# A change to a kernel

A Trainium2 kernel in raw Bass. Each change is traced through the code before it is run; then its result is given, and at the end why.

## The inputs

From the reference program:

~~~python
D_MODEL = 1024
BATCH = 1
SEQ = 512
DEPTH = 1
HEAD_DIM = 64
FOX_HEADS = 8
FOX_W = FOX_HEADS * HEAD_DIM
CONV_WIDTH = 512
CONV_K = 3
NSA_HEADS = 8
NSA_KV_GROUPS = 2
NSA_W = NSA_HEADS * HEAD_DIM
NSA_KV_W = NSA_KV_GROUPS * HEAD_DIM
CMP_LEN = 32
CMP_STRIDE = 16
SEL_LEN = 64
SEL_TOP = 16
WIN = 512
Q_BLOCK = 128
D_FF = 2816
FFN_CONV_K = 3
N_BRANCH = 3
EPS = 1e-6
NEG_INF = -1e30
FORCE_BONUS = 1e4
IN_SIZES = (D_MODEL, D_MODEL, D_MODEL,
            FOX_W, FOX_W, FOX_W, FOX_HEADS,
            CONV_WIDTH, CONV_WIDTH, CONV_WIDTH,
            NSA_W,
            NSA_KV_W, NSA_KV_W,
            NSA_KV_W, NSA_KV_W,
            NSA_KV_W, NSA_KV_W,
            NSA_HEADS * 3)
IN_DIM = sum(IN_SIZES)
FOX_F_OFFSET = 3 * D_MODEL + 3 * FOX_W
kernel_name = 'hybrid_fox_shortconv_nsa_block'
~~~

The reference program's inputs, by name, type and shape:

~~~text
x: float32 [1, 512, 1024]
norm_mix_g: float32 [1, 1024]
w_in: float32 [1, 1024, 7456]
b_in: float32 [1, 7456]
cmp_pe_k: float32 [1, 32, 64]
cmp_w1_k: float32 [1, 2048, 64]
cmp_w2_k: float32 [1, 64, 64]
cmp_pe_v: float32 [1, 32, 64]
cmp_w1_v: float32 [1, 2048, 64]
cmp_w2_v: float32 [1, 64, 64]
sc_conv_w: float32 [1, 3, 512]
w_br_a: float32 [1, 512, 1024]
w_br_b: float32 [1, 512, 1024]
w_br_c: float32 [1, 512, 1024]
w_o: float32 [1, 1024, 1024]
norm_ffn_g: float32 [1, 1024]
w_up: float32 [1, 1024, 5632]
ffn_conv_w: float32 [1, 3, 2816]
w_down: float32 [1, 2816, 1024]
norm_final_g: float32 [1024]
~~~

## The kernel

This version passes the check below. Parts that the changes do not touch are left out, as marked.

~~~python
import concourse.bass as bass
from concourse import mybir
from contextlib import ExitStack
D_MODEL = 1024
SEQ = 512
HEAD_DIM = 64
FOX_HEADS = 8
NSA_HEADS = 8
BR_W = 512
D_FF = 2816
CMP_LEN = 32
CMP_STRIDE = 16
EPS = 1e-6
NEG = -8e30
SCALE = HEAD_DIM ** -0.5
P128 = 128
KT = D_MODEL // P128
QT = SEQ // P128
FT = D_FF // P128
PAIRS = FOX_HEADS // 2
CH = KT * P128
O_GA, O_GB, O_GC = 0, D_MODEL, 2 * D_MODEL
O_FQ = 3 * D_MODEL
O_FK = O_FQ + BR_W
O_FV = O_FK + BR_W
O_FF = O_FV + BR_W
O_CB = O_FF + FOX_HEADS
O_CC = O_CB + BR_W
O_CX = O_CC + BR_W
O_NQ = O_CX + BR_W
O_KC = O_NQ + BR_W
O_VC, O_KS, O_VS, O_KW, O_VW = (O_KC + P128 * n for n in range(1, 6))
O_NG = O_VW + P128
C_GATE = 0
C_FQ, C_FK = 24, 28
C_CB, C_CC, C_CX = 32, 36, 40
# ... lines 37 to 43 left out
C_PEV = 3 * FT
# ... lines 45 to 65 left out
N_BLK = SEQ // CMP_STRIDE
CZ_W = 2 * N_BLK + 2
HALF_R = CMP_STRIDE // 2
P_LEN = [P128 * (i + 1) for i in range(QT)]
P_OFF = [0, 128, 384, 768]
P_ALL = sum(P_LEN)
T_LEN = [SEQ - P128 * j for j in range(QT)]
T_OFF = [0, 512, 1024, 896]
def hybrid_block(nc, x, norm_mix_g, w_in, b_in, cmp_pe_k, cmp_w1_k, cmp_w2_k, cmp_pe_v, cmp_w1_v,
                 cmp_w2_v, sc_conv_w, w_br_a, w_br_b, w_br_c, w_o, norm_ffn_g, w_up, ffn_conv_w,
                 w_down, norm_final_g, out):
    F = mybir.dt.float32
    R = mybir.dt.float32r
# ... lines 79 to 85 left out
    with ExitStack() as ctx:
        def sb(name, shape, dt=F, scope=ctx):
            return scope.enter_context(nc.sbuf_tensor(name, shape, dt))
        def sem(name):
            return ctx.enter_context(nc.semaphore(name))
        raw = sb("raw", [P128, 2, CH])
        w_hi = sb("w_hi", [P128, 2, CH], R)
        w_lo = sb("w_lo", [P128, 2, CH], R)
        with ExitStack() as s:
            y_out = sb("y_out", [P128, QT, D_MODEL], F, s)
            last_raw = sb("last_raw", [P128, D_MODEL], F, s)
            last_hi = sb("last_hi", [P128, D_MODEL], R, s)
            last_lo = sb("last_lo", [P128, D_MODEL], R, s)
        h_hi = sb("h_hi", [P128, KT, SEQ], R)
        h_lo = sb("h_lo", [P128, KT, SEQ], R)
        ident = sb("ident", [P128, P128])
        ones = sb("ones", [P128, P128])
        cols1 = sb("cols1", [P128, N_COLS1])
        cols2 = sb("cols2", [P128, N_COLS2])
# ... lines 105 to 118 left out
        br_hi = sb("br_hi", [P128, 2 * PAIRS, SEQ], R)
        br_lo = sb("br_lo", [P128, 2 * PAIRS, SEQ], R)
        att = ExitStack()
        q_hi = sb("q_hi", [P128, SEQ], R, att)
        q_lo = sb("q_lo", [P128, SEQ], R, att)
        nk_hi = sb("nk_hi", [P128, 4, SEQ], R, att)
        nk_lo = sb("nk_lo", [P128, 4, SEQ], R, att)
        vn = sb("vn", [P128, 2, 2, QT, P128], R, att)
# ... lines 127 to 134 left out
        pt_lo = sb("pt_lo", [P128, 2, P_ALL], R, att)
        pt_hi = sb("pt_hi", [P128, 2, P_ALL], R, att)
        mx2 = sb("mx2", [P128, 2, QT, 2], F, att)
        mx = sb("mx", [P128, 2, QT], F, att)
        neg_mx = sb("neg_mx", [P128, 2, QT], F, att)
        p_sum = sb("p_sum", [P128, 2, QT], F, att)
        p_inv = sb("p_inv", [P128, 2, QT], F, att)
# ... lines 142 to 157 stand in the diff
        hid_b = sb("hid_b", [HEAD_DIM, 2], F, att)
        hid_k = sb("hid_k", [HEAD_DIM, 2 * N_BLK], F, att)
        alibi = sb("alibi", [P128, 2, SEQ], F, att)
        pad_att = sb("pad_att", [P128, 16], F, att)
        with ExitStack() as s:
            fv_hi = sb("fv_hi", [P128, QT, BR_W], R, s)
            fv_lo = sb("fv_lo", [P128, QT, BR_W], R, s)
            vp = sb("vp", [P128, 2, QT, P128], R, s)
            k_hi = sb("k_hi", [P128, SEQ], R, s)
            k_lo = sb("k_lo", [P128, SEQ], R, s)
# ... lines 168 to 173 left out
            conv_u = sb("conv_u", [P128, SEQ], F, s)
            lg_t = sb("lg_t", [P128, QT, V2_W - V2_V], F, s)
            vb = sb("vb", [P128, BR_W + V2_W], F, s)
# ... lines 177 to 183 stand in the diff
            c_hi = sb("c_hi", [P128, PAIRS, SEQ], R, s)
            c_lo = sb("c_lo", [P128, PAIRS, SEQ], R, s)
            g_a = sb("g_a", [P128, SEQ], F, s)
# ... lines 187 to 189 left out
        att.close()
# ... lines 191 to 194 left out
        act_hi = sb("act_hi", [P128, FT, SEQ], R, ffn)
        act_lo = sb("act_lo", [P128, FT, SEQ], R, ffn)
# ... lines 197 to 204 left out
        S = [ctx.enter_context(nc.psum_tensor(f"s_bank{n}", [P128, SEQ], F)) for n in range(5)]
        O = ctx.enter_context(nc.psum_tensor("o_bank", [P128, SEQ], F))
        Z = [ctx.enter_context(nc.psum_tensor(f"z_bank{n}", [P128, SEQ], F)) for n in range(2)]
        banks = [*S, O, *Z]
# ... lines 209 to 218 left out
        consts = sem("consts")
# ... lines 220 to 233 left out
        vf_ready = sem("vf_ready"); vf_hi = sem("vf_hi"); vf_lo = sem("vf_lo")
        v2_ready = sem("v2_ready"); v2_hi = sem("v2_hi"); v2_lo = sem("v2_lo")
        q_hi_done = sem("q_hi_done"); k_hi_done = sem("k_hi_done"); nk_hi_done = sem("nk_hi_done")
# ... lines 237 to 243 stand in the diff
        exp_done = sem("exp_done")
        inv_ready = sem("inv_ready")
        normed = sem("normed")
# ... lines 247 to 254 left out
        gelu_done = sem("gelu_done")
        cmp_done = sem("cmp_done"); cmp_hi = sem("cmp_hi"); cmp_lo = sem("cmp_lo")
        c_scored = sem("c_scored"); c_step = sem("c_step"); c_exp = sem("c_exp")
        c_ready = sem("c_ready"); c_t = sem("c_t"); c_t_hi = sem("c_t_hi"); c_t_lo = sem("c_t_lo")
# ... lines 259 to 266 left out
        down_done = sem("down_done"); x2_turned = sem("x2_turned"); x2_kept = sem("x2_kept")
        last_loaded = sem("last_loaded"); last_hi_done = sem("last_hi_done"); last_lo_done = sem("last_lo_done")
        y_added = sem("y_added"); y_sqd = sem("y_sqd"); y_ms = sem("y_ms"); y_sqrt = sem("y_sqrt"); y_rs = sem("y_rs")
# ... lines 270 to 278 stand in the diff
            if b < 4:
                return tile[:, b // 2, SEQ * (b % 2):SEQ * (b % 2) + SEQ], S[b][:, :]
            return tile[:, :, 2 * SEQ:P_ALL], S[4][:, :].rearrange("p (a q) -> p a q", a=2)
# ... lines 282 to 285 left out
        def load_v2_part(queue, n, logits):
            k0, k1 = V2_K[n]
            to = raw[:, n % 2, 0:V2_W * (k1 - k0)].rearrange("p (k m) -> p k m", m=V2_W)
            if logits:
                cols, done = ((V2_V, O_FF, FOX_HEADS), (V2_V + FOX_HEADS, O_NG, 3 * NSA_HEADS)), lg_loaded[n]
            else:
                cols, done = ((0, O_VS, P128), (P128, O_VW, P128)), raw_loaded[n % 2]
            for c, o, m in cols:
                queue.dma_start(to[:, :, c:c + m], w_k[:, k0:k1, o:o + m]).then_inc(done, 16)
        @block.sync
        def _(sp):
# ... lines 297 to 301 left out
            def load8(n, slot, src, col):
                raw_free(n)
                for h in range(2):
                    sp.dma_start(view(slot, KT)[:, 4 * h:4 * h + 4, :],
                                 src[:, 4 * h:4 * h + 4, ds(col, P128)]).then_inc(raw_loaded[slot], 16)
            def load_nq(n, slot, t):
                raw_free(n)
                for g in range(2):
                    sp.dma_start(view(slot, KT)[:, :, 64 * g:64 * g + 64],
                                 w_k[:, :, ds(O_NQ + 256 * g + HEAD_DIM * t, HEAD_DIM)]).then_inc(raw_loaded[slot], 16)
# ... lines 312 to 318 left out
            rows = [(0, 32, b_in[O_GA:O_FV]), (C_CB, 12, b_in[O_CB:O_NQ]),
# ... lines 320 to 327 left out
            for c, n, src in rows:
                sp.dma_start(rows1[c:c + n, :], src.rearrange("(r m) -> r m", m=P128)).then_inc(rows_loaded, 16)
            for g in range(2):
                sp.dma_start(rows1[C_NQ:C_NQ + PAIRS, 64 * g:64 * g + 64],
                             b_in[O_NQ + 256 * g:O_NQ + 256 * g + 256].rearrange("(r m) -> r m", m=HEAD_DIM)) \
                    .then_inc(rows_loaded, 16)
            sp.dma_start(rows1[C_PEK:C_PEK + CMP_LEN, 0:HEAD_DIM], cmp_pe_k[0]).then_inc(rows_loaded, 16)
            sp.dma_start(rows2[C_PEV:C_PEV + CMP_LEN, 0:HEAD_DIM], cmp_pe_v[0]).then_inc(rows_loaded, 16)
            sp.dma_start(rows2[0:C_PEV, :], ffn_conv_w[0].rearrange("k (r m) -> (k r) m", m=P128)).then_inc(rows_loaded, 16)
# ... lines 337 to 434 left out
            sp.dma_start(g_out[:, :], norm_final_g.rearrange("(a n) -> a n", a=1).to_broadcast([P128, D_MODEL])).then_inc(g_loaded, 16)
            out_v = out[0].rearrange("(t p) n -> p t n", p=P128)
            for t in range(QT):
                for h, done in enumerate((y_low, y_high)):
                    sp.wait_ge(done, t + 1)
                    cols = slice(BR_W * h, BR_W * h + BR_W)
                    sp.dma_start(out_v[:, t, cols], y_out[:, t, cols]).then_inc(y_stored, 16)
            sp.wait_ge(y_stored, 32 * QT)
        @block.gpsimd
        def _(pool):
            def split_lo(slot, n, wide=CH):
                pool.wait_ge(hi_split, n + 1)
                pool.tensor_tensor(w_lo[:, slot, 0:wide], raw[:, slot, 0:wide], w_hi[:, slot, 0:wide].bitcast(F), ALU.subtract) \
                    .then_inc(lo_split, 1)
            pool.memset(rows1[:, HEAD_DIM:P128], 0.0).then_inc(rows_zero, 1)
            pool.memset(rows2[:, HEAD_DIM:P128], 0.0).then_inc(rows_zero, 1)
            pool.memset(ident[:, :], 0.0).then_inc(consts, 1)
            pool.memset(ones[:, :], 1.0).then_inc(consts, 1)
            pool.wait_ge(consts, 1)
            pool.affine_select(out=ident[:, :], in_=ident[:, :], compare_op=ALU.not_equal, fill=1.0,
                               base=0, pattern=[[-1, P128]], channel_multiplier=1).then_inc(consts, 1)
            pool.memset(tri[:, :], 0.0).then_inc(consts, 1)
            pool.memset(f_one[:, :], 1.0).then_inc(consts, 1)
            pool.memset(c_mask[:, :, :, :], 1.0).then_inc(consts, 1)
            pool.iota(c_bias[:, :, :, :], [[-P128, QT], [0, 2], [CMP_STRIDE, CMP_LEN]], base=CMP_LEN - 1,
                      channel_multiplier=-1, allow_small_or_imprecise_dtypes=True).then_inc(consts, 1)
            pool.wait_ge(consts, 7)
            pool.affine_select(out=tri[:, :], in_=tri[:, :], compare_op=ALU.is_ge, fill=NEG,
                               base=0, pattern=[[-1, P128]], channel_multiplier=1).then_inc(consts, 1)
            pool.affine_select(out=c_mask[:, :, :, :], in_=c_mask[:, :, :, :], compare_op=ALU.is_ge, fill=0.0,
                               base=1 - CMP_LEN, pattern=[[P128, QT], [0, 2], [-CMP_STRIDE, CMP_LEN]],
                               channel_multiplier=1).then_inc(consts, 1)
            for a in range(2):
                pool.tensor_scalar(c_bias[:, :, a, :], c_bias[:, :, a, :], 0.5 ** (1 + 4 * a), None, ALU.mult).then_inc(consts, 1)
            pool.wait_ge(consts, 11)
            pool.affine_select(out=c_bias[:, :, :, :], in_=c_bias[:, :, :, :], compare_op=ALU.is_ge, fill=4 * NEG,
# ... lines 471 to 480 stand in the diff
                split_lo_v2(n)
            for n in range(N_V2, N_FOX + 1):
                split_lo(n % 2, n)
            pool.wait_ge(consts, N_CONST)
            with pool.Fori(0, PAIRS) as i:
# ... lines 486 to 490 left out
                for a in range(2):
                    pool.tensor_tensor(f_diag[:, a, :, :], f_bias[:, a, :].rearrange("p (t m) -> p t m", m=P128),
                                       tri[:, :].rearrange("p (o m) -> p o m", o=1).to_broadcast([P128, QT, P128]), ALU.add) \
# ... lines 494 to 497 left out
                for lo, src in enumerate((fv_hi, fv_lo)):
# ... lines 499 to 518 left out
            pool.tensor_tensor(last_lo[:, :], last_raw[:, :], last_hi[:, :].bitcast(F), ALU.subtract).then_inc(last_lo_done, 1)
            split_lo(1, N_END - 1)
        @block.tensor
        def _(pe):
            def mm3(out, w, r, first, last):
                pe.matmul(out, w[0], r[0], start=first, stop=False)
                pe.matmul(out, w[0], r[1], start=False, stop=False)
                return pe.matmul(out, w[1], r[0], start=False, stop=last)
# ... lines 527 to 530 left out
            def project(slot, z, n, z_count, act=(h_hi, h_lo), ready=None):
                pe.wait_ge(z_free[z], z_count)
                pe.wait_ge(lo_split, n + 1)
                for k in range(KT):
                    if ready:
                        pe.wait_ge(ready, k + 1)
                    mm = mm3(Z[z][:, :], wt(slot, k), (act[0][:, k, :], act[1][:, k, :]), k == 0, k == KT - 1)
                mm.then_inc(tile_done, 1)
            def branch(slot, z, n, z_count, br, k0):
                pe.wait_ge(z_free[z], z_count)
                pe.wait_ge(lo_split, n + 1)
                for k in range(PAIRS):
# ... lines 543 to 567 stand in the diff
                        mm = pe.transpose(S[bank][:, col + P128 * (i - j):col + P128 * (i - j + 1)],
                                          p_f[:, a, P_OFF[i] + P128 * j:P_OFF[i] + P128 * (j + 1)], ident[:, :])
                    return mm
                for a in range(2):
                    pe.wait_ge(normed, 2 * pair + a + 1)
# ... lines 573 to 577 left out
            def product(v, pair, first, last):
                for b, tiles in enumerate((((0, 0),), ((0, 1), (0, 3)), ((1, 0),), ((1, 1), (1, 3)), ((0, 2), (1, 2)))):
                    pe.wait_ge(pt_lo_done, 5 * pair + b + 1 + 1)
                    for a, j in tiles:
                        o = T_OFF[j]
                        to = (O, S[0])[a][:, P128 * j:SEQ]
                        pe.matmul(to, v[:, a, j, :], pt_hi[:, a, o:o + T_LEN[j]], start=first[a] and j == 0, stop=False)
                        mm = pe.matmul(to, v[:, a, j, :], pt_lo[:, a, o:o + T_LEN[j]], start=False, stop=last[a] and j == 2)
                return mm
            for done in (pv_done, c_t):
                pe.sem_inc(done, 1)
            def x_tile(k, t):
                return pe.transpose(x_bank[k][:, P128 * t:P128 * t + P128], x_n[:, t, P128 * k:P128 * k + P128], ident[:, :])
            pe.wait_ge(consts, 3)
# ... lines 592 to 596 left out
            pe.transpose(Z[1][:, 0:N_COLS1], rows1[:, :], ident[0:N_COLS1, 0:N_COLS1])
            pe.transpose(Z[1][:, P128:P128 + N_COLS2], rows2[:, :], ident[0:N_COLS2, 0:N_COLS2]).then_inc(cols_t, 1)
# ... lines 599 to 603 left out
            for t in range(QT):
                mm = x_tile(KT - 1, t)
            mm.then_inc(x_t, 1)
            for n, (k0, k1) in enumerate(V2_K):
                pe.wait_ge(lo_split, n + 1)
                for k in range(k0, k1):
# ... lines 610 to 613 left out
                    for t in range(QT):
                        if k == 0:
                            pe.wait_ge(h_lo_done, t + 1)
                        toks = slice(P128 * t, P128 * t + P128)
                        mm = mm3(v2_bank[t][:, 0:V2_W], (h_hi[:, k, toks], h_lo[:, k, toks]), w, k == 0, k == KT - 1)
                mm.then_inc(tile_done, 1)
            for n in range(N_V2, N_FOX):
                pe.wait_ge(lo_split, n + 1)
                for kk in range(2):
                    k = 2 * (n - N_V2) + kk
                    w = [p[:, n % 2, BR_W * kk:BR_W * kk + BR_W] for p in (w_hi, w_lo)]
                    for t in range(QT):
                        if k == 0 and t == QT - 1:
                            pe.wait_ge(v2_ready, 1)
                        toks = slice(P128 * t, P128 * t + P128)
                        mm = mm3(S[t][:, :], (h_hi[:, k, toks], h_lo[:, k, toks]), w, k == 0, k == KT - 1)
                mm.then_inc(tile_done, 1)
                if n == N_V2:
                    pe.wait_ge(lg_ready, QT)
                    for t in range(QT):
                        mm = pe.transpose(Z[1][0:32, P128 * t:P128 * t + P128], lg_t[:, t, :], ident[:, :])
                    mm.then_inc(fg_t, 1)
# ... lines 636 to 656 left out
            for b in range(2):
                pe.wait_ge(cz_ready, 6 * b + 6)
                for r in range(HALF_R):
                    mm = pe.matmul(S[1 + b][:, 0:CZ_W], w1[:, b, r, :, :].rearrange("p h m -> p (h m)"), cz[:, b, r, :],
                                   start=(r == 0), stop=(r == HALF_R - 1))
                mm.then_inc(hid_done, 1)
            project(N_NSA % 2, 0, N_NSA, Z_NSA[0])
            pe.wait_ge(gelu_done, 1)
            for g in range(2):
# ... lines 666 to 674 stand in the diff
                z0, z1 = Z_NSA[0] + z, Z_NSA[1] + z
                if not first:
                    project(1, 0, n, z0)
                project(0, 1, n + 1, z1)
                pe.wait_ge(z_free[0], z0 + 1)
                pe.wait_ge(pt_lo_done, 5 * (PAIRS + 2 * i) + 1)
                pe.wait_ge(o_lo_done, PAIRS + i + 1)
                pe.wait_ge(cmp_lo, 3)
# ... lines 683 to 706 stand in the diff
                branch(1, 1, n + 6, z1 + 3, 0, 0)
                branch(1, 0, n + 6, z0 + 4, PAIRS, 4)
                transposes(PAIRS + 2 * i + 1)
# ... lines 710 to 715 left out
            for kind, m in MIX_ORDER:
# ... lines 717 to 719 left out
                else:
                    pe.wait_ge(lo_split, n + 1)
                    pe.wait_ge(o_lo_done, 2 * PAIRS + 1)
                    for mt in range(2):
                        pe.wait_ge(z_free[tau % 2], Z_MIX[tau % 2] + tau // 2)
                        for k in range(PAIRS):
                            mm = mm3(Z[tau % 2][:, :], wt(n % 2, k, 4, P128 * mt), (c_hi[:, k, :], c_lo[:, k, :]),
                                     k == 0, k == PAIRS - 1)
                        mm.then_inc(tile_done, 1)
# ... lines 729 to 731 left out
            for m in range(KT):
                if m >= 4:
                    pe.wait_ge(xr_copied, m - 3)
                for t in range(QT):
                    mm = pe.transpose(S[m % 4][:, P128 * t:P128 * t + P128], x_r[:, t, P128 * m:P128 * m + P128], ident[:, :])
                mm.then_inc(xr_t, 1)
# ... lines 738 to 741 left out
            pe.matmul(S[4][:, :], ones[:, :], x_acc[:, :], start=True, stop=True).then_inc(ss_done, 1)
            def turn_x2(h):
                for t in range(QT):
                    for m in range(4):
                        mm = pe.transpose(S[t][:, P128 * m:P128 * m + P128], x2[:, 4 * h + m, P128 * t:P128 * t + P128], ident[:, :])
                    mm.then_inc(x2_turned, 1)
# ... lines 748 to 755 left out
            def down(j, t, h, whi, wlo, first, last):
                toks, cols = slice(P128 * t, P128 * t + P128), slice(BR_W * h, BR_W * h + BR_W)
                return mm3(banks[2 * t + h][:, :], (act_hi[:, j, toks], act_lo[:, j, toks]), (whi[:, cols], wlo[:, cols]), first, last)
            pe.wait_ge(x2_kept, 2 * QT)
            for j in range(FT - 2):
# ... lines 761 to 763 left out
                for t in range(QT):
                    for h in range(2):
                        if j == 0 and t == QT - 1:
                            pe.wait_ge(z_free[h], Z_UP[h] + FT)
                        mm = down(j, t, h, w_hi[:, n % 2, :], w_lo[:, n % 2, :], j == 0, False)
# ... lines 769 to 778 left out
        def _(act):
# ... lines 780 to 830 left out
            act.activation(fg[:, :], Z[1][0:FOX_HEADS, :], ACT.Copy).then_inc(z_free[1], 1)
# ... lines 832 to 841 left out
            for t in range(QT):
                act.wait_ge(vf_ready, t + 1)
                act.activation(fv_hi[:, t, :], v_f[:, t, :], ACT.Copy).then_inc(vf_hi, 1)
            def gate_c(m, z, tiles):
                act.wait_ge(tile_done, tiles)
                act.activation(g_c[:, m, :], Z[z][:, :], ACT.Tanh, bias=half_b[:, 16 + m:17 + m], scale=0.5).then_inc(z_free[z], 1)
            def fox_q(i):
                act.wait_ge(tile_done, T_FOX + 6 * i + 1)
                evac_hi(q_hi[:, :], Z[0][:, :], q_hi_done, cols1[:, ds(C_FQ + i, 1)])
                split_hi_in_loop(1, 3 * i + 5, T_FOX + 6 * i + 1)
            def fox_pair(i, last):
# ... lines 853 to 868 left out
                act.activation(conv_u[:, :], conv_t[:, 2:SEQ + 2], ACT.Copy, scale=cols1[:, ds(C_SC + 8 + i, 1)]).then_inc(conv_w2, 1)
# ... lines 870 to 873 left out
                act.activation(br_hi[:, PAIRS + i, :], conv_c[:, :], ACT.Copy).then_inc(conv_hi, 1)
# ... lines 875 to 882 left out
                for a, acc in enumerate((O, S[0])):
                    rows = slice(64 * a, 64 * a + 64)
                    act.activation(br_hi[rows, i, :], acc[rows, :], ACT.Copy).then_inc(o_hi_done, 1)
            fox_q(0)
            with act.Fori(0, PAIRS - 1) as i:
                fox_pair(i, False)
            fox_pair(PAIRS - 1, True)
            gate_c(5, 1, T_CMP + 2)
# ... lines 891 to 897 stand in the diff
            act.activation(act_cell[:, 2:3], eps_c[:, :], ACT.Exp)
            def nsa_q(i):
                T, L = T_NSA + 10 * i, 4 * i + N_NSA // 2
                act.wait_ge(tile_done, T + 1)
                evac_hi(q_hi[:, :], Z[0][:, :], q_hi_done, cols1[:, ds(C_NQ + i, 1)])
# ... lines 903 to 913 stand in the diff
                if not first:
                    split_hi_in_loop(0, L + 2, T)
                    nsa_q(i)
                def tanh_gate(dst, z, col):
                    act.activation(dst, Z[z][:, :], ACT.Tanh, bias=half_b[:, col], scale=0.5).then_inc(z_free[z], 1)
# ... lines 919 to 924 left out
                act.wait_ge(c_step, 5 * i + 3)
                act.activation(c_p[:, :, :, :], c_p[:, :, :, :], ACT.Exp).then_inc(c_exp, 1)
                act.wait_ge(gb_used, 2 * i + 1)
                act.wait_ge(tile_done, T + 3)
                tanh_gate(g_b[:, :], 0, ds(8 + 2 * i, 1))
                split_hi_in_loop(1, L + 3, T + 3)
# ... lines 931 to 937 stand in the diff
                split_hi_in_loop(1, L + 4, T + 6)
                act.wait_ge(pv_s_done, i + 1)
                act.activation(o_s[:, :], S[0][:, :], ACT.Copy).then_inc(o_saved, 1)
# ... lines 941 to 951 left out
                act.activation(c_hi[0:64, i, :], O[0:64, :], ACT.Copy).then_inc(o_hi_done, 1)
                act.wait_ge(o_sum, 2 * i + 1)
                act.activation(c_hi[64:P128, i, :], o_s[64:P128, :], ACT.Copy).then_inc(o_hi_done, 1)
# ... lines 955 to 957 left out
            def mix_high(m):
                act.wait_ge(mix_done, m + 1)
                act.activation(br_hi[:, m, :], mix[:, m, :], ACT.Copy, scale=0.5).then_inc(mix_hi, 1)
# ... lines 961 to 976 left out
            for m in range(KT):
                split_hi((N_WO + m + 1) % 2, N_WO + m + 1, T_WO + m)
                act.wait_ge(xr_t, m + 1)
                act.activation(x2[:, m, :], S[m % 4][:, :], ACT.Copy).then_inc(xr_copied, 1)
                act.wait_ge(z_free[m % 2], Z_WO[m % 2] + m // 2 + 1)
                act.activation(h_hi[:, m, :], x2[:, m, :], ACT.Copy, scale=cols1[:, C_GFFN + m:C_GFFN + m + 1]).then_inc(xg_hi, 1)
            split_hi((N_UP + 1) % 2, N_UP + 1, T_UP)
            act.wait_ge(ss_done, 1)
            act.activation(rstd[:, :], S[4][:, :], ACT.Sqrt, bias=eps_c[:, :], scale=1.0 / D_MODEL).then_inc(rs_sqrt, 1)
            def keep_x2(h):
                for t in range(QT):
                    act.wait_ge(x2_turned, QT * h + t + 1)
                    act.activation(x2_t[:, t, BR_W * h:BR_W * h + BR_W], S[t][:, :], ACT.Copy).then_inc(x2_kept, 1)
# ... lines 990 to 1033 left out
        def _(dve):
# ... lines 1035 to 1046 left out
            def mask_tile(a, i, k0, k1, bias, top):
                bank, col, _ = score_at[a, i]
# ... lines 1049 to 1066 left out
            for t in range(QT):
# ... lines 1068 to 1071 left out
                for p in range(parts):
                    cols = slice(D_MODEL // parts * p, D_MODEL // parts * (p + 1))
# ... lines 1074 to 1099 left out
            dve.tensor_scalar(gates[:, :, :, :], lg_t[:, :, FOX_HEADS:].rearrange("p t (h b) -> p b h t", b=3),
                              0.5, 0.5, ALU.mult, ALU.add).then_inc(gates_ready, 1)
            dve.wait_ge(fe_step, 3)
            dve.scalar_tensor_tensor(fe[:, :], fg[:, :], 0.0, fe[:, :], ALU.min, ALU.subtract).then_inc(fe_step, 1)
            dve.wait_ge(consts, 5)
            dve.wait_ge(fe_step, 4)
            dve.tensor_tensor_scan(fe[:, :], f_one[:, :], fe[:, :], 0.0, ALU.mult, ALU.add).then_inc(fe_step, 1)
            dve.wait_ge(fe_step, 5)
            dve.tensor_scalar(fe[:, :], fe[:, :], -1.0 / SCALE, None, ALU.mult).then_inc(fe_step, 1)
            dve.wait_ge(tile_done, N_FOX)
            for t in range(QT):
                dve.tensor_tensor(v_f[:, t, :], S[t][:, :], vb[:, 0:BR_W], ALU.add).then_inc(vf_ready, 1)
            for t in range(QT):
                dve.wait_ge(vf_hi, t + 1)
                dve.tensor_tensor(fv_lo[:, t, :], v_f[:, t, :], fv_hi[:, t, :].bitcast(F), ALU.subtract).then_inc(vf_lo, 1)
            def fox_q_lo(i):
                dve.wait_ge(q_hi_done, i + 1)
                sub_lo(q_lo[:, :], Z[0][:, :], cols1[:, ds(C_FQ + i, 1)], q_hi[:, :], z_free[0])
            def fox_pair(i, last):
# ... lines 1119 to 1122 left out
                dve.wait_ge(consts, N_CONST)
# ... lines 1124 to 1133 left out
                dve.tensor_scalar(neg_mx[:, :, :], mx[:, :, :], -1.0, None, ALU.mult).then_inc(neg_ready, 1)
# ... lines 1135 to 1140 left out
                dve.scalar_tensor_tensor(conv_t[:, 2:SEQ + 2], Z[0][:, :], cols1[:, ds(C_CX + i, 1)], conv_c[:, :],
                                         ALU.add, ALU.mult).then_inc(z_free[0], 1)
# ... lines 1143 to 1145 left out
                for tap in (1, 0):
                    dve.scalar_tensor_tensor(conv_u[:, :], conv_t[:, tap:SEQ + tap], cols1[:, ds(C_SC + 4 * tap + i, 1)], conv_u[:, :],
                                             ALU.mult, ALU.add).then_inc(conv_step, 1)
                    dve.wait_ge(conv_step, 3 * i + 2 - tap + 1)
                dve.tensor_tensor(conv_c[:, :], conv_u[:, :], conv_b[:, :], ALU.mult).then_inc(conv_step, 1)
# ... lines 1151 to 1153 left out
                dve.tensor_tensor(br_lo[:, PAIRS + i, :], conv_c[:, :], br_hi[:, PAIRS + i, :].bitcast(F), ALU.subtract).then_inc(conv_lo, 1)
                pt_low(i)
                if not last:
                    fox_q_lo(i + 1)
# ... lines 1158 to 1163 stand in the diff
                    dve.tensor_tensor(br_lo[rows, i, :], acc[rows, :], br_hi[rows, i, :].bitcast(F), ALU.subtract).then_inc(o_mid, 1)
                for a, (acc, rows, others) in enumerate(halves):
                    dve.wait_ge(o_mid, 2 * i + a + 1)
                    op = dve.tensor_tensor(br_lo[rows, i, :], acc[others, :], br_lo[rows, i, :].bitcast(F), ALU.add)
                op.then_inc(o_lo_done, 1)
            def group_rows(b, pe_col, pe_cols):
                for s in range(2):
                    to = slice(64 * s, 64 * s + 64)
                    for g in range(2):
                        rows = slice(64 * g, 64 * g + 64)
                        hi, lo = (t[rows, b, :].bitcast(F).rearrange("p (c s r) -> p s r c", s=2, r=HALF_R)[:, s, :, :] for t in (nk_hi, nk_lo))
                        dve.tensor_tensor(cz[to, b, :, N_BLK * g:N_BLK * g + N_BLK], hi, lo, ALU.add).then_inc(cz_ready, 1)
                    dve.tensor_copy(cz[to, b, :, 2 * N_BLK:CZ_W],
                                    pe_cols[0:64, pe_col:pe_col + CMP_LEN].rearrange("p (h s r) -> p s r h", h=2, s=2)[:, s, :, :]) \
                        .then_inc(cz_ready, 1)
            fox_q_lo(0)
# ... lines 1180 to 1186 stand in the diff
            for b in range(2):
                dve.wait_ge(hid_done, b + 1)
                dve.tensor_copy(hid_s[:, b, :], S[1 + b][64:P128, 0:CZ_W]).then_inc(hid_ready, 1)
            for b in range(2):
                dve.wait_ge(hid_ready, b + 1)
# ... lines 1192 to 1202 stand in the diff
                z0, z1 = Z_NSA[0] + 5 * i, Z_NSA[1] + 5 * i
                def softmax_scores(pair):
                    for a, t in score_at:
                        wait_scores(pair, a, t)
                        op = mask_tile(a, t, 0, P_LEN[t], alibi[:, a, SEQ - P_LEN[t]:SEQ], mx[:, a, t:t + 1])
                    op.then_inc(masked, 1)
                    dve.wait_ge(masked, pair + 1 + 1)
                    dve.tensor_scalar(neg_mx[:, :, :], mx[:, :, :], -1.0, None, ALU.mult).then_inc(neg_ready, 1)
                def gated_norm(pair, br):
                    for a in range(2):
                        invert(pair, a)
                        dve.wait_ge(inv_ready, 4 * pair - 2 * PAIRS + 2 * a + 1)
                        g = gates[:, br, 4 * a:4 * a + 4, :][:, ds(i, 1), :].rearrange("p h t -> p (h t)")
                        dve.tensor_tensor(p_inv[:, a, :], p_inv[:, a, :], g, ALU.mult).then_inc(inv_ready, 1)
                        dve.wait_ge(inv_ready, 4 * pair - 2 * PAIRS + 2 * a + 2)
                        normalise(a)
                dve.wait_ge(q_hi_done, PAIRS + i + 1)
                sub_lo(q_lo[:, :], Z[0][:, :], cols1[:, ds(C_NQ + i, 1)], q_hi[:, :], z_free[0])
                softmax_scores(PAIRS + 2 * i)
                flat = "p t a c -> p (t a) c"
# ... lines 1223 to 1230 stand in the diff
                dve.tensor_tensor(cp, cp, c_mx[:, :, :].rearrange("p t (a o) -> p (t a) o", o=1).to_broadcast([P128, 2 * QT, CMP_LEN]),
                                  ALU.subtract).then_inc(c_step, 1)
                gated_norm(PAIRS + 2 * i, 1)
                dve.wait_ge(c_exp, i + 1)
                dve.tensor_reduce(c_sum[:, :, :].rearrange("p t a -> p (t a)"), cp, AX.X, ALU.add).then_inc(c_red, 1)
                dve.wait_ge(c_red, 4 * i + 1)
                dve.reciprocal(c_sum[:, :, :], c_sum[:, :, :]).then_inc(c_red, 1)
                dve.wait_ge(c_red, 4 * i + 2)
                dve.tensor_tensor(c_sum[:, :, :], c_sum[:, :, :],
                                  gates[:, 0, :, :].rearrange("p (a h) t -> p h t a", a=2)[:, ds(i, 1), :, :]
# ... lines 1241 to 1248 stand in the diff
                    dve.scalar_tensor_tensor(mix[:, m, :], g_a[:, :], 1.0, Z[1][:, :], ALU.add, ALU.mult).then_inc(z_free[1], 1)
                    dve.wait_ge(z_free[0], z_b)
                    dve.wait_ge(tile_done, t + 2)
                    dve.scalar_tensor_tensor(g_b[:, :], g_b[:, :], 1.0, Z[0][:, :], ALU.add, ALU.mult).then_inc(z_free[0], 1)
                    dve.wait_ge(z_free[1], z_a + 1)
                    dve.wait_ge(z_free[0], z_b + 1)
                    dve.tensor_tensor(mix[:, m, :], mix[:, m, :], g_b[:, :], ALU.add).then_inc(gb_used, 1)
# ... lines 1256 to 1262 stand in the diff
                dve.tensor_scalar(alibi[:, :, :], alibi[:, :, :], 0.5, None, ALU.mult).then_inc(c_step, 1)
                dve.tensor_scalar(c_bias[:, :, :, :], c_bias[:, :, :, :], 0.5, None, ALU.mult).then_inc(c_step, 1)
                dve.wait_ge(c_step, 5 * i + 5)
# ... lines 1266 to 1268 left out
                top, low = slice(0, 64), slice(64, P128)
                dve.wait_ge(pv_done, PAIRS + i + 1 + 1)
                dve.wait_ge(o_saved, i + 1)
                dve.tensor_tensor(o_s[low, :], S[0][low, :], o_s[low, :], ALU.add).then_inc(o_sum, 1)
                dve.tensor_tensor(o_t[low, :], S[0][top, :], o_s[top, :], ALU.add).then_inc(o_sum, 1)
                dve.wait_ge(o_hi_done, 2 * PAIRS + 2 * i + 1)
                dve.tensor_tensor(c_lo[top, i, :], O[top, :], c_hi[top, i, :].bitcast(F), ALU.subtract).then_inc(o_mid, 1)
                dve.wait_ge(o_hi_done, 2 * PAIRS + 2 * i + 2)
                dve.tensor_tensor(c_lo[low, i, :], o_s[low, :], c_hi[low, i, :].bitcast(F), ALU.subtract).then_inc(o_mid, 1)
                dve.wait_ge(o_mid, 2 * PAIRS + 2 * i + 1)
                dve.tensor_tensor(c_lo[top, i, :], O[low, :], c_lo[top, i, :].bitcast(F), ALU.add)
                dve.wait_ge(o_mid, 2 * PAIRS + 2 * i + 2)
                dve.wait_ge(o_sum, 2 * i + 2)
                dve.tensor_tensor(c_lo[low, i, :], o_t[low, :], c_lo[low, i, :].bitcast(F), ALU.add).then_inc(o_lo_done, 1)
            tau = 0
            for kind, m in MIX_ORDER:
# ... lines 1285 to 1287 left out
                for mt in (m, m + 1):
# ... lines 1289 to 1292 left out
                    dve.scalar_tensor_tensor(g, g, 1.0, Z[z][:, :], ALU.add, ALU.mult).then_inc(z_free[z], 1)
                    dve.wait_ge(z_free[z], Z_MIX[z] + tau // 2 + 1)
                    dve.tensor_tensor(mix[:, mt, :], mix[:, mt, :], g, ALU.add).then_inc(mix_done, 1)
                    tau += 1
                for mt in (m, m + 1):
                    dve.wait_ge(mix_hi, mt + 1)
                    dve.scalar_tensor_tensor(br_lo[:, mt, :], mix[:, mt, :], 0.5, br_hi[:, mt, :].bitcast(F),
                                             ALU.mult, ALU.subtract).then_inc(mix_lo, 1)
            for m in range(KT):
# ... lines 1302 to 1304 left out
                dve.tensor_tensor(x2[:, m, :], Z[z][:, :], x2[:, m, :], ALU.add).then_inc(z_free[z], 1)
                dve.wait_ge(z_free[z], Z_WO[z] + m // 2 + 1)
                dve.wait_ge(xg_hi, m + 1)
                dve.scalar_tensor_tensor(h_lo[:, m, :], x2[:, m, :], cols1[:, C_GFFN + m:C_GFFN + m + 1], h_hi[:, m, :].bitcast(F),
                                         ALU.mult, ALU.subtract).then_inc(xg_lo, 1)
# ... lines 1310 to 1312 left out
                dve.tensor_tensor(sq[:, :], x2[:, m, :], x2[:, m, :], ALU.mult).then_inc(sq_done if m else acc_done, 1)
                if m:
                    dve.wait_ge(sq_done, m)
                    dve.tensor_tensor(x_acc[:, :], x_acc[:, :], x_sq[:, :], ALU.add).then_inc(acc_done, 1)
# ... lines 1317 to 1339 left out
            def add_residual(t, h):
                cols = slice(BR_W * h, BR_W * h + BR_W)
# ... lines 1342 to 1379 left out
~~~

## The check

Each version is built for the chip and then run in the instruction-level simulator with its race detector on. The run must end, and the outputs must be finite and agree with the reference within bounds. A version can fail by a data race, a semaphore race, a deadlock, NaN or inf, wrong values, a read of memory that it has not written, or a refusal by the build. The simulator fills memory that was never written with NaN and refuses most reads of bytes that still belong to an earlier tile.

## Change 1, to the kernel above

~~~diff
--- before.py
+++ after.py
@@ -142,16 +142,15 @@
         gates = sb("gates", [P128, 3, NSA_HEADS, QT], F, att)
         c_bias = sb("c_bias", [P128, QT, 2, CMP_LEN], F, att)
         c_mask = sb("c_mask", [P128, QT, 2, CMP_LEN], F, att)
-        c_pad = sb("c_pad", [P128, QT + 1, 2, CMP_LEN], F, att)
-        c_p = c_pad[:, 0:QT, :, :]
+        c_p = sb("c_p", [P128, QT, 2, CMP_LEN], F, att)
+        c_d = sb("c_d", [P128, QT, 2, 2 * CMP_LEN], F, att)
         c_mx = sb("c_mx", [P128, QT, 2], F, att)
         c_sum = sb("c_sum", [P128, QT, 2], F, att)
         pad_c = sb("pad_c", [P128, 32], F, att)
-        c_pt_hi = sb("c_pt_hi", [64, SEQ], R, att)
-        c_pt_lo = sb("c_pt_lo", [64, SEQ], R, att)
-        kc_hi = sb("kc_hi", [P128, 2 * N_BLK], R, att)
-        kc_lo = sb("kc_lo", [P128, 2 * N_BLK], R, att)
-        vc = sb("vc", [64, P128], R, att)
+        c_pt = sb("c_pt", [P128, SEQ], R, att)
+        kc = sb("kc", [P128, 2, 2 * N_BLK], R, att)
+        kc_hi, kc_lo = kc[:, 0, :], kc[:, 1, :]
+        vc = sb("vc", [P128, 2, P128], R, att)
         cz = sb("cz", [P128, 2, HALF_R, CZ_W], F, att)
         hid_s = sb("hid_s", [HEAD_DIM, 2, CZ_W], F, att)
         hid_t = sb("hid_t", [HEAD_DIM, 2, 2 * N_BLK], F, att)
@@ -177,7 +176,7 @@
             w1 = sb("w1", [P128, 2, HALF_R, 2, HEAD_DIM], F, s)
             w2k = sb("w2k", [HEAD_DIM, 2, P128], F, s)
             w2v = sb("w2v", [HEAD_DIM, HEAD_DIM], F, s)
-            hid_v = sb("hid_v", [HEAD_DIM, 2, 2 * N_BLK], F, s)
+            hid_v = sb("hid_v", [HEAD_DIM, 2, 2, 2 * N_BLK], F, s)
         with ExitStack() as s:
             g_c = sb("g_c", [P128, KT, SEQ], F, s)
             mix = sb("mix", [P128, KT, SEQ], F, s)
@@ -237,7 +236,7 @@
         vpad = sem("vpad"); diag_ready = sem("diag_ready")
         conv_t_done = sem("conv_t_done"); conv_w2 = sem("conv_w2"); conv_step = sem("conv_step")
         conv_hi = sem("conv_hi"); conv_lo = sem("conv_lo")
-        a1_scored = sem("a1_scored")
+        half_scored = sem("half_scored")
         scored = sem("scored")
         masked = sem("masked")
         neg_ready = sem("neg_ready")
@@ -270,9 +269,9 @@
         g_loaded = sem("g_loaded")
         y_gained = sem("y_gained"); y_low = sem("y_low"); y_high = sem("y_high"); y_stored = sem("y_stored")
         neg_pre = sem("neg_pre")
-        c_red = sem("c_red")
+        c_red = sem("c_red"); c_half = sem("c_half")
         eps_ready = sem("eps_ready")
-        N_CONST = 17
+        N_CONST = 16
         x_bank = [S[4], O, Z[0], S[3], S[0], S[1], S[2], Z[1]]
         v2_bank = x_bank[0:QT]
         def pt_part(tile, b):
@@ -471,10 +470,9 @@
                                base=1 - CMP_LEN, pattern=[[P128, QT], [0, 2], [-CMP_STRIDE, CMP_LEN]],
                                channel_multiplier=1).then_inc(consts, 1)
             pool.memset(mx2[:, :, :, :], -3e38).then_inc(consts, 1)
-            pool.memset(c_pad[:, QT:QT + 1, :, :], 0.0).then_inc(consts, 1)
             pool.memset(conv_t[:, 0:2], 0.0).then_inc(consts, 1)
             pool.memset(w2k[:, :, :], 0.0).then_inc(consts, 1)
-            pool.memset(hid_v[:, :, :], 0.0).then_inc(consts, 1)
+            pool.memset(hid_v[:, :, :, :], 0.0).then_inc(consts, 1)
             def split_lo_v2(n):
                 split_lo(n % 2, n, V2_W * (V2_K[n][1] - V2_K[n][0]))
             for n in range(N_V2):
@@ -543,25 +541,35 @@
                     mm = mm3(Z[z][:, :], wt(slot, k0 + k), (br_hi[:, br + k, :], br_lo[:, br + k, :]), k == 0, k == PAIRS - 1)
                 mm.then_inc(tile_done, 1)
             def scores(kh, kl, pair, saved=None):
-                def qk(heads, i, place):
+                def qk(tiles, done=scored):
                     for part in range(3):
-                        for a in heads:
+                        for a, i, place in tiles:
                             rows, toks = slice(64 * a, 64 * a + 64), slice(P128 * i, P128 * i + P128)
-                            bank, col = place[a]
+                            bank, col = place
                             mm = pe.matmul(S[bank][:, col:col + P_LEN[i]], (q_hi, q_hi, q_lo)[part][rows, toks],
                                            (kh, kl, kh)[part][rows, 0:P_LEN[i]], start=(part == 0), stop=(part == 2))
                             if part == 2 and i != 2:
-                                mm.then_inc(a1_scored if heads == (0,) else scored, 1)
+                                mm.then_inc(done if i == 1 else scored, 1)
+                t3 = ((0, 3, (4, 0)), (1, 3, (2, 0)))
+                t2 = ((0, 2, (1, 0)), (1, 2, (3, 0)))
+                t1 = ((0, 1, (0, 0)), (1, 1, (0, P_LEN[1])))
+                t0 = ((0, 0, (1, P_LEN[2])), (1, 0, (3, P_LEN[2])))
                 if saved is None:
-                    qk((0,), 1, {0: (0, 0)})
-                qk((0, 1), 3, {0: (4, 0), 1: (2, 0)})
-                qk((0, 1), 2, {0: (1, 0), 1: (3, 0)})
-                if saved is not None:
+                    qk(t1[:1], half_scored)
+                    qk(t3)
+                    qk(t2)
+                    qk(t0)
+                    pe.wait_ge(half_scored, pair + 1)
+                    qk(t1[1:])
+                else:
+                    qk(t3)
+                    qk(t2[:1])
                     pe.wait_ge(o_saved, saved)
-                    qk((0,), 1, {0: (0, 0)})
-                qk((0, 1), 0, {0: (1, P_LEN[2]), 1: (3, P_LEN[2])})
-                pe.wait_ge(a1_scored, pair + 1)
-                qk((1,), 1, {1: (0, P_LEN[1])})
+                    qk(t1[1:], half_scored)
+                    qk(t0[:1])
+                    qk(t2[1:])
+                    pe.wait_ge(half_scored, pair + 1)
+                    qk((t0[1], t1[0]))
             def transposes(pair):
                 def pt(a, j, bank, col):
                     for i in range(j, QT):
@@ -666,9 +674,9 @@
                 mm = pe.matmul(S[4][:, N_BLK * g:N_BLK * g + N_BLK], w2k[:, g, :], hid_k[:, N_BLK * g:N_BLK * g + N_BLK],
                                start=True, stop=True)
             mm.then_inc(cmp_done, 1)
-            pe.wait_ge(gelu_done, 3)
+            pe.wait_ge(gelu_done, 5)
             for g in range(2):
-                mm = pe.matmul(O[0:64, 64 * g:64 * g + 64], hid_v[:, g, :], w2v[:, :], start=True, stop=True)
+                mm = pe.matmul(O[:, 64 * g:64 * g + 64], hid_v[:, g, :, :].rearrange("p d c -> p (d c)"), w2v[:, :], start=True, stop=True)
             mm.then_inc(cmp_done, 1)
             def nsa_pair(i, first):
                 n, z = N_NSA + 8 * i, 5 * i
@@ -683,24 +691,22 @@
                 scores(nk_hi[:, 2, :], nk_lo[:, 2, :], PAIRS + 2 * i)
                 for t in range(QT):
                     toks = slice(P128 * t, P128 * t + P128)
-                    mm = mm3(O[:, 64 * t:64 * t + 64], (q_hi[:, toks], q_lo[:, toks]), (kc_hi[:, :], kc_lo[:, :]), True, True)
+                    pe.matmul(O[:, P128 * t:P128 * t + P128], q_hi[:, toks], kc[:, :, :].rearrange("p s c -> p (s c)"), start=True, stop=False)
+                    mm = pe.matmul(O[:, P128 * t:P128 * t + 64], q_lo[:, toks], kc_hi, start=False, stop=True)
                 mm.then_inc(c_scored, 1)
                 project(1, 0, n + 2, z0 + 1)
                 branch(0, 1, n + 3, z1 + 1, 0, 0)
                 branch(0, 0, n + 3, z0 + 2, PAIRS, 4)
                 transposes(PAIRS + 2 * i)
                 pe.wait_ge(consts, N_CONST)
-                pe.wait_ge(c_ready, i + 1)
+                pe.wait_ge(c_ready, 2 * i + 2)
                 for t in range(QT):
-                    mm = pe.transpose(O[:, P128 * t:P128 * t + P128],
-                                      c_pad[:, t:t + 2, :, :].rearrange("p t a c -> p (t a c)"), ident[:, :])
+                    mm = pe.transpose(O[:, P128 * t:P128 * t + P128], c_d[:, t, :, :].rearrange("p d c -> p (d c)"), ident[:, :])
                 mm.then_inc(c_t, 1)
                 project(1, 1, n + 4, z1 + 2)
                 pe.wait_ge(c_t_lo, i + 1)
-                for part, c_pt in enumerate((c_pt_hi, c_pt_lo)):
-                    for a, to in enumerate((O, S[0])):
-                        rows = slice(32 * a, 32 * a + 32)
-                        pe.matmul(to[:, :], vc[rows, :], c_pt[rows, :], start=part == 0, stop=False)
+                for a, to in enumerate((O, S[0])):
+                    pe.matmul(to[:, :], vc[:, a, :], c_pt[:, :], start=True, stop=False)
                 product(vn[:, 0, :, :, :], PAIRS + 2 * i, (False, False), (False, True)).then_inc(pv_s_done, 1)
                 scores(nk_hi[:, 3, :], nk_lo[:, 3, :], PAIRS + 2 * i + 1, i + 1)
                 project(0, 0, n + 5, z0 + 3)
@@ -891,7 +897,8 @@
             split_hi((N_NSA + 1) % 2, N_NSA + 1, T_NSA)
             act.activation(act_cell[:, 1:2], eps_c[:, :], ACT.Gelu_apprx_tanh)
             for b, dst in enumerate(([(hid_k[:, :], slice(0, 2 * N_BLK))],
-                                     [(hid_v[:, g, N_BLK * g:N_BLK * g + N_BLK], slice(N_BLK * g, N_BLK * g + N_BLK)) for g in range(2)])):
+                                     [(hid_v[:, g, d, N_BLK * g:N_BLK * g + N_BLK], slice(N_BLK * g, N_BLK * g + N_BLK))
+                                      for g in range(2) for d in range(2)])):
                 act.wait_ge(hid_sum, 2 * b + 2)
                 for d, cols in dst:
                     act.activation(d, hid_t[:, b, cols], ACT.Gelu_apprx_tanh, bias=hid_b[:, b:b + 1]).then_inc(gelu_done, 1)
@@ -903,11 +910,11 @@
                 split_hi_in_loop(1, L + 2, T + 1)
             nsa_q(0)
             act.wait_ge(cmp_done, 1)
-            act.activation(kc_hi[:, :], S[4][:, 0:2 * N_BLK], ACT.Copy).then_inc(cmp_hi, 1)
+            act.activation(kc_hi, S[4][:, 0:2 * N_BLK], ACT.Copy).then_inc(cmp_hi, 1)
             act.wait_ge(cmp_done, 2)
             for a in range(2):
-                rows, cols = slice(32 * a, 32 * a + 32), slice(64 * a, 64 * a + 64)
-                act.activation(vc[rows, cols], O[rows, cols], ACT.Copy).then_inc(cmp_hi, 1)
+                cols = slice(64 * a, 64 * a + 64)
+                act.activation(vc[:, a, cols], O[:, cols], ACT.Copy).then_inc(cmp_hi, 1)
             def nsa_pair(i, first):
                 T, L = T_NSA + 10 * i, 4 * i + N_NSA // 2
                 z0, z1 = Z_NSA[0] + 5 * i, Z_NSA[1] + 5 * i
@@ -931,7 +938,7 @@
                 split_hi_in_loop(0, L + 4, T + 5)
                 pt_high(PAIRS + 2 * i)
                 act.wait_ge(c_t, i + 1 + 1)
-                act.activation(c_pt_hi[:, :], O[0:64, :], ACT.Copy).then_inc(c_t_hi, 1)
+                act.activation(c_pt[:, :], O[:, :], ACT.Copy).then_inc(c_t_hi, 1)
                 act.wait_ge(z_free[1], z1 + 2)
                 act.wait_ge(tile_done, T + 6)
                 tanh_gate(g_a[:, :], 1, ds(2 * i + 1, 1))
@@ -1158,6 +1165,7 @@
                 else:
                     dve.wait_ge(z_free[1], Z_CMP[1])
                     group_rows(0, C_PEK, cols1)
+                    group_rows(1, C_PEV, cols2)
                 halves = ((O, slice(0, 64), slice(64, P128)), (S[0], slice(64, P128), slice(0, 64)))
                 for a, (acc, rows, others) in enumerate(halves):
                     dve.wait_ge(o_hi_done, 2 * i + a + 1)
@@ -1180,7 +1188,6 @@
             with dve.Fori(0, PAIRS - 1) as i:
                 fox_pair(i, False)
             fox_pair(PAIRS - 1, True)
-            group_rows(1, C_PEV, cols2)
             dve.wait_ge(alibi_ready, 3)
             for a in range(2):
                 dve.tensor_scalar(alibi[:, a, :], alibi[:, a, :], 0.5 ** (1 + 4 * a) / SCALE, None, ALU.mult).then_inc(alibi_scaled, 1)
@@ -1192,11 +1199,11 @@
                 dve.tensor_tensor(hid_t[:, b, :], S[1 + b][0:64, 0:2 * N_BLK], hid_s[:, b, 1:2 * N_BLK + 1], ALU.add).then_inc(hid_sum, 1)
                 dve.tensor_tensor(hid_b[:, b:b + 1], S[1 + b][0:64, 2 * N_BLK:2 * N_BLK + 1], hid_s[:, b, 2 * N_BLK + 1:CZ_W], ALU.add).then_inc(hid_sum, 1)
             dve.wait_ge(cmp_hi, 1)
-            dve.tensor_tensor(kc_lo[:, :], S[4][:, 0:2 * N_BLK], kc_hi[:, :].bitcast(F), ALU.subtract).then_inc(cmp_lo, 1)
+            dve.tensor_tensor(kc_lo, S[4][:, 0:2 * N_BLK], kc_hi.bitcast(F), ALU.subtract).then_inc(cmp_lo, 1)
             for a in range(2):
-                rows, cols, others = slice(32 * a, 32 * a + 32), slice(64 * a, 64 * a + 64), slice(64 - 64 * a, P128 - 64 * a)
+                cols, others = slice(64 * a, 64 * a + 64), slice(64 - 64 * a, P128 - 64 * a)
                 dve.wait_ge(cmp_hi, 2 + a)
-                dve.tensor_tensor(vc[rows, others], O[rows, cols], vc[rows, cols].bitcast(F), ALU.subtract).then_inc(cmp_lo, 1)
+                dve.tensor_tensor(vc[:, a, others], O[:, cols], vc[:, a, cols].bitcast(F), ALU.subtract).then_inc(cmp_lo, 1)
             dve.wait_ge(alibi_scaled, 2)
             with dve.Fori(0, PAIRS) as i:
                 T = T_NSA + 10 * i
@@ -1223,8 +1230,12 @@
                 cp = c_p[:, :, :, :].rearrange(flat)
                 dve.wait_ge(c_t, i + 1)
                 dve.wait_ge(c_scored, i + 1)
-                dve.scalar_tensor_tensor(c_p[:, :, :, :].rearrange("p t a c -> p (t a c)"), O[:, 0:256], SCALE,
-                                         c_bias[:, :, :, :].rearrange("p t a c -> p (t a c)"), ALU.mult, ALU.add).then_inc(c_step, 1)
+                c_o = O[:, :].rearrange("p (t s c) -> p s t c", s=2, c=2 * N_BLK)
+                cp_t = c_p[:, :, :, :].rearrange("p t a c -> p t (a c)")
+                dve.scalar_tensor_tensor(cp_t, c_o[:, 1, :, :], SCALE, c_bias[:, :, :, :].rearrange("p t a c -> p t (a c)"),
+                                         ALU.mult, ALU.add).then_inc(c_half, 1)
+                dve.wait_ge(c_half, i + 1)
+                dve.scalar_tensor_tensor(cp_t, c_o[:, 0, :, :], SCALE, cp_t, ALU.mult, ALU.add).then_inc(c_step, 1)
                 dve.wait_ge(c_step, 5 * i + 1)
                 dve.tensor_reduce(c_mx[:, :, :].rearrange("p t a -> p (t a)"), cp, AX.X, ALU.max).then_inc(c_step, 1)
                 dve.wait_ge(c_step, 5 * i + 2)
@@ -1241,8 +1252,10 @@
                                   .rearrange("p h t a -> p (h t) a"), ALU.mult).then_inc(c_red, 1)
                 dve.tensor_tensor(cp, cp, c_mask[:, :, :, :].rearrange(flat), ALU.mult).then_inc(c_red, 1)
                 dve.wait_ge(c_red, 4 * i + 4)
-                dve.tensor_tensor(cp, cp, c_sum[:, :, :].rearrange("p t (a o) -> p (t a) o", o=1).to_broadcast([P128, 2 * QT, CMP_LEN]),
-                                  ALU.mult).then_inc(c_ready, 1)
+                for d in range(2):
+                    dve.tensor_tensor(c_d[:, :, d, :].rearrange("p t (a c) -> p t a c", a=2), c_p[:, :, :, :],
+                                      c_sum[:, :, :].rearrange("p t (a o) -> p t a o", o=1).to_broadcast([P128, QT, 2, CMP_LEN]),
+                                      ALU.mult).then_inc(c_ready, 1)
                 def gated(m, t, z_a, z_b):
                     dve.wait_ge(z_free[1], z_a)
                     dve.wait_ge(tile_done, t + 1)
@@ -1256,7 +1269,8 @@
                 gated(2 * i, T + 3, z1 + 1, z0 + 2)
                 pt_low(PAIRS + 2 * i)
                 dve.wait_ge(c_t_hi, i + 1)
-                dve.tensor_tensor(c_pt_lo[:, :], O[0:64, :], c_pt_hi[:, :].bitcast(F), ALU.subtract).then_inc(c_t_lo, 1)
+                low = slice(64, P128)
+                dve.tensor_tensor(c_pt[low, :], O[low, :], c_pt[low, :].bitcast(F), ALU.subtract).then_inc(c_t_lo, 1)
                 dve.wait_ge(pv_s_done, i + 1)
                 softmax_scores(PAIRS + 2 * i + 1)
                 dve.wait_ge(masked, PAIRS + 2 * i + 2 + 1)
~~~

### Trace

1. Hunks in order.
 - Tensors: `c_pad` becomes `c_p` and a doubled `c_d`; `c_pt_hi/lo` become one 128-row `c_pt`; `kc` holds hi and lo; `vc` becomes [128,2,128]; `hid_v` gains a dimension d.
 - Semaphores: `a1_scored` is renamed `half_scored`, `c_half` is new, and `N_CONST` goes from 17 to 16.
 - Pool: one memset goes and the `hid_v` memset widens.
 - PE: the order in `scores`; `gelu_done` 5; 128-row V products; two matmuls per t in O; transposes of `c_d` behind `c_ready` 2i+2; two compressed PV matmuls.
 - ACT: four value GELUs, `kc_hi`, `vc`, a full-height copy into `c_pt`.
 - DVE: `group_rows(1)` moves; `kc_lo`, `vc`, the split `c_o` add, two `c_d` writes, `c_pt[low]`.

2. Constants. Pool increments: ident, ones, select (3); tri, f_one, c_mask, c_bias (7); two selects (9); two scalings (11); the c_bias select (12); mx2, conv_t, w2k, hid_v (16). This equals `N_CONST = 16`, and the earlier waits at 7 and 11 keep their places.

3. Space. In `att`: c_pad 1280 B becomes c_p 1024 B; c_d adds 2048; c_pt saves 2048; kc is level; vc adds 512. The net is +256 B, with +512 B more for `hid_v` in the first inner scope. Many tensors are not printed, so the total cannot be formed. Growth is small, and `pad_c` and `pad_att` remain.

4. Value compression. `hid_v` is [64,2,2,64]. ACT writes group g at columns 32g..32g+31 for d = 0 and 1; the rest is the memset's zero. GELU increments are 1 + 4 = 5, matching `pe.wait_ge(gelu_done, 5)`. The stationary operand is 64 rows by 128 columns, so O[:, 64g:64g+64] is written on all 128 partitions. The second `start=True` clears bits only, so the finished first half keeps its data. Rows of the other group are zero in each half, as a K=128 product needs.

5. `vc`. ACT fills `vc[:, a, cols]`, DVE fills `vc[:, a, others]`, and 64 + 64 covers each slice. `cmp_hi` reaches 3 and `cmp_lo` reaches 3, which PE awaits. Are two engines now in O together? After `cmp_hi` 2, DVE reads O[:, 0:64] while ACT may read O[:, 64:128] for a=1. Before, the rows were 0..31 and 32..63, so different quadrants; now all quadrants overlap in one bank. The Trainium skill's PSUM page says read against read in one bank × quadrant also raises `PSUM_COLLISION`. No wait separates these two reads. As data accesses, neither writes O and the `vc` columns are disjoint, so no memory order is broken. Whether the detector reports two reads is not shown. This stays an open hardware hazard.

6. Compressed scores. For t=0..3 the first matmul writes O[128t:128t+128] with start; the second adds q_lo·kc_hi to the first 64 columns. Does a later start spoil an earlier t? It clears bits, not data, and the earlier t is finished. Half 0 is hh+lh and half 1 is hl, whose sum equals `mm3`. `stop` is not set on columns 64..127, but the PSUM page gives `last_mm` no effect, and `product` already leaves such columns unstopped.

7. DVE reading. `(t s c)` is 4·2·64 = 512. `c_o[:,1]` and `cp_t` are both [128,4,64]. The first operation has one PSUM input and increments `c_half`; `dve.wait_ge(c_half, i + 1)` orders the same-engine read of `cp_t`. Counts are 1, 2, .., 4 for i=0..3. `c_step` still gets five per trip: add, max, subtract, alibi, c_bias.

8. `c_d`. The wait `c_red >= 4i+4` precedes both writes. At i=0 they bring `c_ready` to 2, at i=3 to 8, equal to 2i+2. Both d halves are written before PE transposes. On the next trip `dve.wait_ge(c_t, i + 1)`, with the pre-increment of one, means the previous transposes are done. That chain also orders the earlier reads of `c_p` before its rewrite.

9. `c_pt`. Transposed row = 64d + 32a + c, matching `vc` rows. ACT rounds all 128 rows; after `c_t_hi`, DVE replaces rows 64..127 with the residual, elementwise in place. PE waits `c_t_lo`. Then vc·c_pt = V·hi + V·lo, for a=0 into O and a=1 into S[0], each with `start=True`. DVE runs `pt_low` before `c_t_lo`, so S[0] has been drained by then. Both operand halves are declared R, and outputs are written as R.

10. `scores` with `saved is None` keeps its old order. With `saved`, increments are (0,3)→1, (1,3)→2, (0,0)→3, (1,0)→4, (0,1)→5; (1,1) gives `half_scored`. Would DVE read bank 0 early? `wait_scores` and `score_at` are left out. In the old order the banks finish at 4→1, 2→2, 1→3, 3→4, 0→5. In the new one bank 1 ends with (0,0), bank 3 with (1,0), bank 0 with (0,1): the same counts. A wait for (0,1) below 5 would have had DVE in bank 0 while PE wrote (1,1) in the old code, so the old table has reason to use 5.

11. Row tiles. Head 1 writes S[0] columns 256..511 first, and head 0 writes 0..255 only after `half_scored >= pair+1`. Banks 1 and 3 each see a single row tile. S[0] is first touched after `o_saved`. The last call interleaves banks 3 and 0 only. Column ends are 256+256 and 384+128, both 512.

12. `group_rows(1)` now runs before the last pair's output split. It reads `nk_hi/lo[:,1]` and `cols2`. The retained wait `z_free[1] >= Z_CMP[1]` precedes it. The lines that write nk row 1 are left out. The removed span held only `o_hi_done` and `o_mid` waits for other data. `nk` has four rows and there are four fox pairs, so row 1 would be filled before this point. `cz_ready` still reaches 6, then 12. `cz` lies in `att`, outside the reused inner scope. PE needs 12 only after the fox work, so no cycle forms.

13. Weighing. Shapes, counts and producers close. The riskiest new access is (0,1) issued last, supported by increment 5 on bank 0's final matmul. The overlapping ACT and DVE reads of O are the main residual, with unseen space and the `nk` row behind it. A pass is the likelier forecast, a bank conflict the next.

Verdict before the run: it passes the check (chance of passing: 69 in 100).

### Result

The version failed with a data race.

~~~text
PsumBankConflict: PSUM bank conflict (core 0): DVE READ(o_bank) and the earlier Activation READ(o_bank) both use PSUM bank 5, partitions 0-31, and nothing orders them: the earlier instruction is Activation instruction #169 and engine DVE is only synchronized with Activation instructions through #168.
Prior Instruction I-3679 : ACT Activation out=[dt.float32r@vc_set+192:[[256, 128], [1, 64]]] in=[dt.float32@o_bank_set+64:[[512, 128], [1, 64]], 0, 1, 0] func=ActivationFunctionType.Copy  update:S[cmp_hi]++1
Current Instruction I-4640 : DVE TensorTensor wait:S[cmp_hi]>=2 out=[dt.float32r@vc_set+64:[[256, 128], [1, 64]]] in=[dt.float32@o_bank_set:[[512, 128], [1, 64]], dt.float32@vc_set:[[256, 128], [1, 64]]] op=AluOpType.subtract  update:S[cmp_lo]++1
~~~

## Trying a fix

Step 5 found it: Activation #169 is the a=1 copy of O[:, 64:128], which makes `cmp_hi` 3. I-4640 is the DVE subtract for a=0 and waits only for 2. Both read bank 5, partitions 0-31 included; DVE must wait for 3.

~~~diff
--- before.py
+++ after.py
@@ -1203,5 +1203,5 @@
             for a in range(2):
                 cols, others = slice(64 * a, 64 * a + 64), slice(64 - 64 * a, P128 - 64 * a)
-                dve.wait_ge(cmp_hi, 2 + a)
+                dve.wait_ge(cmp_hi, 3)
                 dve.tensor_tensor(vc[:, a, others], O[:, cols], vc[:, a, cols].bitcast(F), ALU.subtract).then_inc(cmp_lo, 1)
             dve.wait_ge(alibi_scaled, 2)
~~~

With `cmp_hi` at 3, both ACT copies out of O are complete before either DVE subtract reads it. ACT needs nothing from DVE between its two copies, so the longer wait closes no cycle, and no count or space changes. What remains is a second fault behind the first, such as the new order in `scores`. A pass is likelier. Chance of passing: 83 in 100.

The patched version passed the check.

The run confirms that ordering the two ACT reads of `O` before the DVE reads was enough to pass; the patched version was not run on a chip. The patch cures the fault, and gives up only the overlap of DVE's a=0 subtract with ACT's a=1 copy. That overlap was the conflict itself. By the printed lines an ACT wait for `cmp_lo` at 2 before the a=1 copy would order the two reads too, with DVE's old wait kept; that was not run.

## Why change 1 failed

The rule stands in the message and on the Trainium skill's PSUM page: two engines in one bank × quadrant must be ordered, reads included. Before the change `O[rows, cols]` took rows 0-31 for a=0 and 32-63 for a=1, so the same wait was safe: the two engines were in different quadrants. A chip would be harmed if the accesses coincide, since the page measures colliding reads as returning wrong data.

The trace in hindsight. Step 5 had the fault in hand and then closed with "Whether the detector reports two reads is not shown" and "This stays an open hardware hazard"; step 13 ranked it as a residual. The check lists a data race among its failures, and the simulator counted this PSUM bank conflict as one. With nothing between the two reads, the conflict outweighed every check that closed. Step 5 concluded "so no memory order is broken" because neither engine writes `O` and the `vc` columns are disjoint; that does not settle it in PSUM, where the rule that the step itself cites covers two reads. Step 13 was also wrong in "The riskiest new access is (0,1) issued last": the unordered reads of `O` were riskier.

Step 4 is right that the two value products can share bank `O`: both are TensorE matmuls issued in order, and the second start clears bits, not data. Step 3's arithmetic holds: -256 + 2048 - 2048 + 512 is +256 B, and `hid_v` adds 512 B. The other residuals of step 13, space and the `nk` row read by `group_rows(1, C_PEV, cols2)`, stand unchanged in the patched version, which passed.

To carry over. When a change brings accesses of two engines into one PSUM bank × quadrant, as by widening an operand from one 32-partition quadrant to several, check that a wait orders them, even if both only read and their columns are disjoint.
